# A change to a kernel

A Trainium2 kernel in raw Bass. Each change is traced through the code before it is run; then its result is given, and at the end why.

## The inputs

From the reference program:

~~~python
D_MODEL = 1024
BATCH = 1
SEQ = 256
DEPTH = 2
CHUNK = 64
HEAD_DIM = 64
N_Q_HEADS = 8
N_KV_HEADS = 2
ATTN_WIDTH = N_Q_HEADS * HEAD_DIM
KV_WIDTH = N_KV_HEADS * HEAD_DIM
WINDOW = 128
WINDOW_CHUNKS = WINDOW // CHUNK
ROPE_DIM = HEAD_DIM // 4
ROPE_THETA = 500000.0
CONV_WIDTH = D_MODEL // 2
CONV_KERNEL = 31
SSM_WIDTH = D_MODEL // 2
SSM_GROUP = 16
SSM_GROUPS = SSM_WIDTH // SSM_GROUP
SSM_STATE = 64
N_BRANCH = 3
D_FF = -(-8 * D_MODEL // (3 * 256)) * 256
EPS = 1e-6
DT_MIN = 1e-3
DT_MAX = 1e-1
NEG_INF = -1e30
OFF_K = ATTN_WIDTH
OFF_V = OFF_K + KV_WIDTH
OFF_CA = OFF_V + KV_WIDTH
OFF_CB = OFF_CA + CONV_WIDTH
OFF_SU = OFF_CB + CONV_WIDTH
OFF_G = OFF_SU + SSM_WIDTH
IN_WIDTH = OFF_G + N_BRANCH * D_MODEL
kernel_name = "hybrid_swa_conformer_s5_adaln_trunk"
~~~

The reference program's inputs, by name, type and shape:

~~~text
x: float32 [1, 256, 1024]
c: float32 [1, 1024]
positions: int32 [1, 256]
w_mod: float32 [2, 1024, 6144]
b_mod: float32 [2, 6144]
norm1_g: float32 [2, 1024]
w_in: float32 [2, 1024, 5376]
attn_sinks: float32 [2, 8]
w_attn_o: float32 [2, 512, 1024]
conv_dw_w: float32 [2, 31, 512]
conv_dw_b: float32 [2, 512]
conv_ln_g: float32 [2, 512]
conv_ln_b: float32 [2, 512]
conv_pw_w: float32 [2, 512, 1024]
ssm_a_re: float32 [2, 32, 64]
ssm_a_im: float32 [2, 32, 64]
ssm_log_dt: float32 [2, 32]
ssm_b_re: float32 [2, 32, 64, 16]
ssm_b_im: float32 [2, 32, 64, 16]
ssm_c_re: float32 [2, 32, 16, 64]
ssm_c_im: float32 [2, 32, 16, 64]
ssm_d: float32 [2, 512]
ssm_glu_a: float32 [2, 512, 1024]
ssm_glu_b: float32 [2, 512, 1024]
w_out: float32 [2, 1024, 1024]
norm2_g: float32 [2, 1024]
w_ffn_in: float32 [2, 1024, 5632]
w_ffn_out: float32 [2, 2816, 1024]
final_norm_g: float32 [1024]
~~~

## The kernel

This version passes the check below. Parts that the changes do not touch are left out, as marked.

~~~python
from contextlib import ExitStack
import numpy as np
import concourse.bass as bass
from concourse import mybir
ALU = mybir.AluOpType
ACT = mybir.ActivationFunctionType
F32 = mybir.dt.float32
F32R = mybir.dt.float32r
I32 = mybir.dt.int32
AX_X = mybir.AxisListType.X
P = 128
D = 1024
T = 256
DEPTH = 2
DK = D // P
# ... lines 16 to 20 left out
TAPS = 31
PAD = TAPS - 1
CW = 512
CT = CW // P
ST = 16
# ... lines 26 to 35 left out
ROUND = 12582912.0
# ... lines 37 to 39 left out
C2 = float(np.float32(np.round((TWO_PI - C1) * 2**22) / 2**22))
C3 = float(np.float32(TWO_PI - C1 - C2))
R_BMOD, R_N1, R_N2, R_DWB, R_LNG, R_LNB, R_D, R_ARE, R_AIM, R_FIN, R_C = 0, 48, 56, 64, 68, 72, 76, 80, 96, 112, 120
M_SH1, M_SC1, M_G1, M_SH2, M_SC2, M_G2 = 0, 8, 16, 24, 32, 40
# ... lines 44 to 50 stand in the diff
        names += [("fg", n), ("fu", n)]
        if n:
            names += [("fo", n - 1)]
    return names + [("fo", FK // 2 - 1)]
NAMES = block_names()
NB = len(NAMES)
AT = {name: i for i, name in enumerate(NAMES)}
N_UNITS = {"ao": 2, "cp": 2, "gla": 2, "glb": 2}
UNIT0 = [sum(N_UNITS.get(NAMES[j][0], 1) for j in range(i)) for i in range(NB + 1)]
BANK0 = [sum(N_UNITS.get(NAMES[j][0], 1) for j in range(i) if NAMES[j][0] != "fo") for i in range(NB + 1)]
# ... lines 61 to 67 stand in the diff
SSM_Y_AT = {SSM_PAIRS[4 * n + 3] + 4: n for n in range(2)}
SSM_SPLIT_AT = SSM_PAIRS[7] + 4
ROPE_Q_AT, ROPE_K_AT = 8, 9
SCORES_AT = {11 + 3 * r: r for r in range(4)}
PROBS_AT = {t + 2: r for t, r in SCORES_AT.items()}
# ... lines 73 to 94 stand in the diff
    return (mi // NB) * UNITS + UNIT0[mi % NB + 1]
def plan_loads():
    items = [("mod", 0, 0, k) for k in range(DK)]
    for l in range(DEPTH):
        for i in range(NB):
            items += [("mod", *m) for m in mods_at(l, i)]
            items.append(("main", l, i))
    count, slot_of, landed, after = [0] * N_RAW, {}, {}, {}
    owner = [None] * N_RAW
    for n, item in enumerate(items):
        s = n % N_RAW
        count[s] += 16 * (N_LOADS.get(NAMES[item[2]][0], 1) if item[0] == "main" else 1)
# ... lines 107 to 113 left out
for _e in ("pool", "dve"):
    for _n, _m in enumerate([(l, i) for l in range(DEPTH) for i in range(NB) if lo_engine(i) == _e]):
        LO_NO[_m] = _n
UNIT_OF = [(l, i, n) for l in range(DEPTH) for i in range(NB) if NAMES[i][0] != "fo" for n in range(N_UNITS.get(NAMES[i][0], 1))]
# ... lines 118 to 125 left out
def trunk(nc, A, out):
    with ExitStack() as ctx:
# ... lines 128 to 131 left out
        bank = [ctx.enter_context(nc.psum_tensor(f"bank{n}", [P, 512], F32)) for n in range(8)]
        b_mod, b_y = bank[2], bank[3]
# ... lines 134 to 145 left out
        ctab = sb("ctab", [P, ST, T])
        stab = sb("stab", [P, ST, T])
        m = sb("m", [P, 4, T])
        prod = [sb(f"prod{n}", [P, 4, T]) for n in range(2)]
        u_ssm = sb("u_ssm", [P, CT, T])
        ys = u_ssm
        uc = sb("uc", [P, CT, PAD + T])
        yc = sb("yc", [P, CT, T])
# ... lines 154 to 166 left out
        ident = sb("ident", [P, P])
        ones = sb("ones", [P, P])
        rot = sb("rot", [P, P])
        consts = sb("consts", [P, 16])
        rows = prod[1][:, 0, 0:P]
        ldt = sb("ldt", [ST, 2])
        ldtr = prod[1][0:ST, 0, P:2 * P]
        taps = prod[0][0:TAPS, 0:2, :].rearrange("p a b -> p (a b)")
        vec = [sb(f"vec{l}", [P, P]) for l in range(DEPTH)]
        ldv = [sb(f"ldv{l}", [P, ST]) for l in range(DEPTH)]
        tapv = [sb(f"tapv{l}", [P, CT, TAPS]) for l in range(DEPTH)]
        sink = sb("sink", [P, DEPTH, NQ])
# ... lines 179 to 183 left out
        small = sb("small", [P, 24, ST])
# ... lines 185 to 189 left out
        csrc = prod[1][:, 2:4, :].rearrange("p a b -> p (a b)").rearrange("p (c n) -> p c n", c=CT)
        bl = sb("bl", [P, 2, CT, P])
        cl = sb("cl", [P, 3, CT, P])
# ... lines 193 to 200 left out
        s_rows = [sem(f"rows_landed{l}") for l in range(DEPTH)]
# ... lines 202 to 204 left out
        s_dve, s_act = sem("dve_step"), sem("act_step")
        s_out = sem("out_stored")
        ldt_spread, vec_tr, vec_cp, x_tr, x_cp, silu_c, c_ready = (
            sem(n) for n in "ldt_spread vec_tr vec_cp x_tr x_cp silu_c c_ready".split())
        mod_row, mod_tr, mod_ready = (
            sem(n) for n in "mod_row mod_tr mod_ready".split())
        sq_ready, stat_ready, rms_ready, h_ready, hhi_ready, hlo_ready = (
            sem(n) for n in "sq_ready stat_ready rms_ready h_ready hhi_ready hlo_ready".split())
        diag_ready, rinv_ready = sem("diag_ready"), sem("rinv_ready")
        u_ready, bu_ready, bu_used, prod_ready, y_ready, y_used, ys_hi, ys_lo = (
            sem(n) for n in "u_ready bu_ready bu_used prod_ready y_ready y_used ys_hi ys_lo".split())
# ... lines 216 to 227 left out
        rope_ang, rope_sin, rope_tab, tab_ang, tab_sin, tab_ready = (
            sem(n) for n in "rope_ang rope_sin rope_tab tab_ang tab_sin tab_ready".split())
# ... lines 230 to 235 left out
        def small_vectors(eng, l):
            for r0, n, name in ((R_BMOD, 48, "b_mod"), (R_N1, 8, "norm1_g"), (R_N2, 8, "norm2_g"), (R_DWB, 4, "conv_dw_b"),
                                (R_LNG, 4, "conv_ln_g"), (R_LNB, 4, "conv_ln_b"), (R_D, 4, "ssm_d")):
                eng.dma_start(rows[r0:r0 + n, :], A[name][l].rearrange("(r c) -> r c", c=P)).then_inc(s_rows[l], 16)
            for r0, name in ((R_ARE, "ssm_a_re"), (R_AIM, "ssm_a_im")):
                eng.dma_start(rows[r0:r0 + ST, :], A[name][l].rearrange("(s g) n -> s (g n)", g=2)).then_inc(s_rows[l], 16)
            eng.dma_start(rows[R_FIN:R_FIN + DK, :], A["final_norm_g"].rearrange("(r c) -> r c", c=P)).then_inc(s_rows[l], 16)
            eng.dma_start(rows[R_C:R_C + DK, :], A["c"].rearrange("b (r c) -> (b r) c", c=P)).then_inc(s_rows[l], 16)
            eng.dma_start(ldt[:, :], A["ssm_log_dt"][l].rearrange("(s g) -> s g", g=2)).then_inc(s_rows[l], 16)
            eng.dma_start(taps, A["conv_dw_w"][l]).then_inc(s_rows[l], 16)
# ... lines 246 to 253 left out
        def late_constants(eng):
            eng.dma_start(ones[:, :], A["c_ones"]).then_inc(s_const2, 16)
            eng.dma_start(rot[:, :], A["c_rot"]).then_inc(s_const2, 16)
            eng.dma_start(iota[:, :], A["c_iota"]).then_inc(s_const2, 16)
            eng.dma_start(posi, A["positions"].to_broadcast([P, T])).then_inc(s_const2, 16)
            eng.dma_start(sink[:, :, :], A["attn_sinks"].rearrange("(o l) q -> o l q", o=1).to_broadcast([P, DEPTH, NQ])).then_inc(s_const2, 16)
        @block.sync
# ... lines 261 to 266 stand in the diff
                k4 = dst.rearrange("p (k n) -> p k n", k=4)
                if kind in ("su", "ca", "cb", "ga", "gc", "gs", "kv"):
                    c0 = {"su": OFF_SU, "ca": OFF_CA, "cb": OFF_CB, "ga": OFF_G, "gc": OFF_G + D, "gs": OFF_G + 2 * D, "kv": OFF_K}[kind] + BC * n
                    return [(k8, by_k(w_in, l)[:, :, c0:c0 + BC])]
# ... lines 271 to 276 left out
                if kind in ("cp", "gla", "glb"):
                    w = A[{"cp": "conv_pw_w", "gla": "ssm_glu_a", "glb": "ssm_glu_b"}[kind]]
# ... lines 279 to 281 left out
                if kind in ("fg", "fu"):
# ... lines 283 to 285 left out
            for n, item in enumerate(ITEMS):
                was = AFTER[item]
                if was and was[0] == "main":
                    e = lo_engine(was[2])
                    sp.wait_ge(s_lo[e], LO_NO[(was[1], was[2])] + 1)
                elif was:
                    sp.wait_ge(s_modused, MOD_NO[was] + 1)
                dst = raw[SLOT[item]][:, :]
                if item[0] == "mod":
                    _, l, ng, k = item
                    sp.dma_start(dst, A["w_mod"][l, k * P:(k + 1) * P, ng * MODC:(ng + 1) * MODC]).then_inc(s_land[SLOT[item]], 16)
                else:
                    if item[1:] == (0, PREP_AT) and DEPTH > 1:
                        sp.wait_ge(gl_read, 4)
                        small_vectors(sp, 1)
                    for d, src in main(item[1], item[2], dst):
                        sp.dma_start(d, src).then_inc(s_land[SLOT[item]], 16)
                    if item[1] == 0 and DEPTH > 1 and item[2] == AT[("wo", 0)]:
                        sp.wait_ge(bc_src, 4)
                        b_and_c(sp, 1)
            for j in range(2):
                sp.wait_ge(fin_cp, 2 * j + 2)
                sp.dma_start(out[0, j * P:(j + 1) * P, :], h[:, 4 * j:4 * j + 4, :].rearrange("p a b -> p (a b)")).then_inc(s_out, 16)
            sp.wait_ge(s_out, 32)
        @block.tensor
        def _(pe):
# ... lines 312 to 316 left out
            def unit_bank(l, i, n=0):
                b = l * BANKS + BANK0[i] + n
                if b >= 2:
                    pl, pi, pn = UNIT_OF[b - 2]
                    kind, kn = NAMES[pi]
                    done, value = {
                        "su": (u_ready, 2 * pl + kn + 1), "q": (qk_ready, 3 * pl + kn + 1),
                        "kv": (qk_ready, 3 * pl + 3),
                        "cb": (sigb_ready, 2 * pl + kn + 1), "ca": (uc_ready, 2 * pl + kn + 1),
                        "ga": (gate_ready, 12 * pl + kn + 1), "gc": (gate_ready, 12 * pl + 5 + kn), "gs": (gate_ready, 12 * pl + 9 + kn),
                        "ao": (ao_read, 4 * pl + 2 * kn + pn + 1), "cp": (cp_read, 4 * pl + 2 * kn + pn + 1),
                        "glb": (glsig_ready, 4 * pl + 2 * kn + pn + 1), "gla": (gl_read, 4 * pl + 2 * kn + pn + 1),
                        "wo": (x_mid, 4 * pl + kn + 1), "fg": (silu_ready, NF * pl + kn + 1), "fu": (act_ready, NF * pl + kn + 1),
# ... lines 330 to 332 left out
            def mod_block(l, ng, k):
                item = ("mod", l, ng, k)
                pe.wait_ge(s_land[SLOT[item]], LANDED[item])
                if MOD_NO[item] == 0:
# ... lines 337 to 345 stand in the diff
                              start=(k == 0), stop=(k == DK - 1), skip_group_check=True)
                last.then_inc(s_modused, 1)
            def mod_columns(n):
                pe.wait_ge(mod_row, n + 1)
                for j in range(4):
                    last = mm(b_mod[:, 4 * j:4 * j + 4], modrow[:, j * P:(j + 1) * P], consts[:, 0:4], start=(j == 0), stop=(j == 3), skip_group_check=True)
                last.then_inc(mod_tr, 1)
            def mean_square(n):
                if n == 0:
                    pe.wait_ge(s_const2, 16 * 5)
                elif n % 2:
                    pe.wait_ge(y_used, n + 1)
                elif n < 2 * DEPTH:
                    pe.wait_ge(bc_cp, 4 * (n // 2 + 1))
                for k in range(DK):
                    if k % 2 == 0:
                        pe.wait_ge(sq_ready, 4 * n + k // 2 + 1)
                    for j in range(2):
                        last = mm(b_y[:, j:j + 1], h[:, k, j * P:(j + 1) * P], ones[:, 0:1], start=(k == 0 and j == 0), stop=(k == DK - 1), skip_group_check=True)
                last.then_inc(stat_ready, 1)
            def spread(n):
                pe.wait_ge(diag_ready, n + 1)
                mm(b_y[:, T:2 * T], ones[:, :], rinv[:, :], start=True, stop=True, skip_group_check=True).then_inc(rinv_ready, 1)
            def ssm_in(l, pair):
                n = l * ST + 2 * pair
# ... lines 371 to 381 left out
            def ssm_out(l, pair):
                n = l * ST + 2 * pair
# ... lines 384 to 386 left out
                if pair == 0:
                    pe.wait_ge(h_ready, H_PER_LAYER * l + DK)
                for c, w in enumerate((0, 2, 2, 1)):
                    for t in (2 * pair, 2 * pair + 1):
                        r = 32 * (t % 4)
                        half = (t // 4) % 2
                        last = mm(b_y[r:r + 32, half * T:(half + 1) * T], cl[:, w, t // 4, r:r + 32], prod[t % 2][:, c, :],
# ... lines 394 to 405 left out
            def v_transposes(l):
                for c, t0 in enumerate((0, CHUNK, P)):
                    last = nc.tensor.transpose(b_mod[:, c * P:(c + 1) * P], vT[:, t0:t0 + P], ident[:, :])
                last.then_inc(vt_ready, 1)
            def scores(l, r):
                n = 4 * l + r
                j, g = divmod(r, 2)
                p = slice(g * HEAD, (g + 1) * HEAD)
# ... lines 414 to 426 left out
            def probs_t(l, r):
# ... lines 428 to 433 left out
                for t in range(4):
                    last = nc.tensor.transpose(b_t[:, t * P:(t + 1) * P], pr[:, t, :], ident[:, :])
                last.then_inc(pt_ready, 1)
            def attend(l, r):
                n = 4 * l + r
                j, g = divmod(r, 2)
                p = slice(g * HEAD, (g + 1) * HEAD)
# ... lines 441 to 449 left out
            def conv_stat(l, n):
# ... lines 451 to 454 left out
                for c in range(CT):
                    last = mm(b_t[:, n * T:(n + 1) * T], ones[:, :], src[:, c, :], start=(c == 0), stop=(c == CT - 1), skip_group_check=True)
                last.then_inc(csum_ready if n == 0 else cvar_ready, 1)
            def bc_transposes(l, n):
# ... lines 459 to 469 stand in the diff
                last.then_inc(bc_tr, 1)
            def main_block(l, i, middle):
                kind, n = NAMES[i]
# ... lines 473 to 477 left out
                if n == 0 and kind in ("su", "wo", "fg"):
                    o = unit_bank(l, i)
                    for k in range(DK):
                        done = H_PER_LAYER * l + H0[kind] + (k // 2 if kind == "wo" else k) + 1
# ... lines 482 to 486 left out
                elif kind in ("ao", "cp", "gla", "glb"):
                    if n == 0 and kind != "gla":
                        pe.wait_ge({"ao": at_lo, "cp": c_lo, "glb": ys_lo}[kind], {"ao": 4 * (l + 1), "cp": l + 1, "glb": l + 1}[kind])
                    for half in range(2):
                        o = unit_bank(l, i, half)
                        for c in range(2):
                            cols = slice((2 * half + c) * P, (2 * half + c + 1) * P)
# ... lines 494 to 498 left out
                elif kind == "fo":
# ... lines 500 to 520 left out
                        if c == 0:
                            middle()
                    last.then_inc(s_unit, 1)
            def small_columns(l):
# ... lines 525 to 535 stand in the diff
                    rotate(l, 0)
                    rotate(l, 1)
                if t == ROPE_K_AT:
                    rotate(l, 2)
                    v_transposes(l)
                if t in PROBS_AT:
                    probs_t(l, PROBS_AT[t])
                if t in ATTEND_AT:
                    attend(l, ATTEND_AT[t])
                if t in SCORES_AT:
                    scores(l, SCORES_AT[t])
                if t in SSM_OUT_AT:
                    ssm_out(l, SSM_OUT_AT[t])
                if t in SSM_IN_AT:
                    ssm_in(l, SSM_IN_AT[t])
                if t in (CONV_MEAN_AT, CONV_VAR_AT):
                    conv_stat(l, int(t == CONV_VAR_AT))
# ... lines 553 to 555 left out
            pe.wait_ge(vec_cp, 1)
            for k in range(DK):
                for j in range(2):
                    last = nc.tensor.transpose(bank[4 + k // 2][:, (k % 2) * T + j * P:(k % 2) * T + (j + 1) * P],
                                               h[:, 4 * j + k // 2, (k % 2) * P:(k % 2 + 1) * P], ident[:, :])
                if k % 2:
                    last.then_inc(x_tr, 1)
            mean_square(0)
            for k in range(DK):
                if k >= 4:
                    bc_transposes(0, k - 4)
# ... lines 567 to 589 stand in the diff
                    last = nc.tensor.transpose(bank[4 + 2 * j + k // 4][:, (k % 4) * P:(k % 4 + 1) * P], x[:, k, j * P:(j + 1) * P], ident[:, :])
                    if k % 4 == 3:
                        last.then_inc(fin_tr, 1)
        @block.gpsimd
        def _(pool):
            for l in range(DEPTH):
                for i in range(NB):
# ... lines 597 to 602 left out
                    nc.gpsimd.tensor_tensor(wlo[mi % N_LO][:, :], raw[SLOT[("main", l, i)]][:, :], whi[mi % N_HI][:, :].bitcast(F32),
                                            ALU.subtract).then_inc(s_lo["pool"], 1)
        @block.scalar
        def _(act):
            step = Steps(s_act)
# ... lines 608 to 610 left out
            def hi(mi):
                if mi >= DEPTH * NB:
# ... lines 613 to 621 left out
            def norm(n):
                for c in range(4):
                    if n == 0:
                        act.wait_ge(x_cp, 4)
                    elif n % 2:
                        act.wait_ge(x_mid, 4 * (n // 2) + c + 1)
                        act.wait_ge(hlo_ready, H_PER_LAYER * (n // 2) + H0["fg"])
                    else:
                        act.wait_ge(x_next, 4 * (n // 2 - 1) + c + 1)
                    fn(h[:, 2 * c:2 * c + 2, :], x[:, 2 * c:2 * c + 2, :], ACT.Square).then_inc(sq_ready, 1)
                act.wait_ge(stat_ready, n + 1)
                fn(rt[:, :], b_y[:, 0:2], ACT.Sqrt, bias=consts[:, 7:8], scale=1.0 / D).then_inc(rms_ready, 1)
            def norm_hi(l, kind, shift):
                for k in range(DK):
                    act.wait_ge(h_ready, H_PER_LAYER * l + H0[kind] + k + 1)
                    fn(hhi[:, k, :], h[:, k, :], ACT.Identity, bias=modv[:, shift + k:shift + k + 1]).then_inc(hhi_ready, 1)
            def mix_hi(l, c):
                act.wait_ge(h_ready, H_PER_LAYER * l + H0["wo"] + c + 1)
                fn(hhi[:, 2 * c:2 * c + 2, :], h[:, 2 * c:2 * c + 2, :], ACT.Copy).then_inc(hhi_ready, 1)
            def mod_copy(n):
# ... lines 642 to 644 left out
                fn(modrow[:, :], b_mod[:, :], ACT.Copy).then_inc(mod_row, 1)
            def prep(l):
                act.wait_ge(vec_cp, l + 1)
                fn(small[:, 0, :], ldv[l][:, :], ACT.Exp).then_inc(prep_exp, 1)
# ... lines 649 to 652 left out
                fn(small[:, 7, :], small[:, 5, :], ACT.Sin, scale=0.5).then_inc(prep_sin, 1)
            def bc_copy(l, n):
                act.wait_ge(bc_tr, 4 * l + n + 1)
                src = b_y[:, :].rearrange("p (c s) -> p c s", c=CT)
                if n < 2:
                    fn(bl[:, n], src, ACT.Copy).then_inc(bc_cp, 1)
                elif n == 2:
                    fn(cl[:, 0], src, ACT.Copy)
                    fn(cl[:, 1], src, ACT.Copy, scale=-1.0).then_inc(bc_cp, 1)
                else:
                    fn(cl[:, 2], src, ACT.Copy, scale=-1.0).then_inc(bc_cp, 1)
            def table(l, n):
                q = slice(4 * n, 4 * n + 4)
# ... lines 666 to 671 stand in the diff
                if n:
                    act.wait_ge(pt_ready, n)
                for t in range(4):
                    fn(pr[:, t, :], b_s[:, t * KEYS:(t + 1) * KEYS], ACT.Exp, bias=nmx[:, t:t + 1], scale=HEAD ** -0.5, accum_out=den[:, t:t + 1])
# ... lines 676 to 679 left out
            def att_hi(l, r):
                j, g = divmod(r, 2)
                p = slice(g * HEAD, (g + 1) * HEAD)
                act.wait_ge(pv_ready, 4 * l + r + 1)
                fn(bhi[p, :, j * P:(j + 1) * P], b_t[p, :].rearrange("p (t q) -> p t q", t=4), ACT.Copy).then_inc(at_hi, 1)
            def conv_mean(l):
                act.wait_ge(csum_ready, l + 1)
                fn(mean[:, :], b_t[:, 0:T], ACT.Copy, scale=1.0 / CW).then_inc(mean_ready, 1)
                act.wait_ge(cent_ready, l + 1)
                fn(uc[:, :, 0:T], yc[:, :, :], ACT.Square).then_inc(csq_ready, 1)
            def conv_silu(l):
                act.wait_ge(cvar_ready, l + 1)
                fn(mean[:, :], b_t[:, T:2 * T], ACT.Sqrt, bias=consts[:, 7:8], scale=1.0 / CW).then_inc(cstd_ready, 1)
                act.wait_ge(cnorm_ready, l + 1)
                for c in range(CT):
                    last = fn(yc[:, c, :], yc[:, c, :], ACT.Silu, scale=vec[l][:, R_LNG + c:R_LNG + c + 1], bias=vec[l][:, R_LNB + c:R_LNB + c + 1])
# ... lines 696 to 699 left out
            def ssm_hi(l):
                act.wait_ge(y_used, 2 * (l + 1))
                act.wait_ge(s_unit, used(l * NB + AT[("cp", 1)]))
                fn(bhi[:, :, :], ys[:, :, :], ACT.Copy).then_inc(ys_hi, 1)
            def post(l, i):
                kind, n = NAMES[i]
                two = slice(2 * n, 2 * n + 2)
                if kind == "su":
                    fn(u_ssm[:, two, :], halves(unit(l, i)), ACT.Copy).then_inc(u_ready, 1)
                elif kind == "q":
                    fn(qT[:, two, :], halves(unit(l, i)), ACT.Copy).then_inc(qk_ready, 1)
                elif kind == "kv":
# ... lines 712 to 714 left out
                elif kind == "cb":
# ... lines 716 to 718 left out
                elif kind in ("ga", "gc", "gs"):
                    b = unit(l, i)
                    if kind != "ga":
                        act.wait_ge(ao_read if kind == "gc" else cp_read, 4 * l + n + 1)
                    fn(gate[:, two, :], halves(b), ACT.Sigmoid).then_inc(gate_ready, 1)
                elif kind == "glb":
# ... lines 725 to 729 left out
                elif kind == "fg":
# ... lines 731 to 735 left out
                elif kind == "fu":
# ... lines 737 to 741 left out
            def side(l, t):
                if t in PROBS_AT:
                    probs_copy(l, PROBS_AT[t])
                if t in ATTEND_AT:
                    att_hi(l, ATTEND_AT[t])
                if t in SCORES_AT:
                    softmax_exp(l, SCORES_AT[t])
                if t == CONV_MEAN_AT:
                    conv_mean(l)
                if t == CONV_VAR_AT:
# ... lines 752 to 758 stand in the diff
            act.wait_ge(vec_cp, 1)
            fn(cact[:, :], vec[0][:, R_C:R_C + DK], ACT.Silu).then_inc(silu_c, 1)
            prep(0)
            for n in range(4):
                act.wait_ge(x_tr, n + 1)
                fn(x[:, 2 * n:2 * n + 2, :], halves(bank[4 + n][:, :]), ACT.Copy).then_inc(x_cp, 1)
            norm(0)
# ... lines 766 to 781 stand in the diff
                            prep(l + 1)
                        if i in BC_TR_AT:
                            bc_copy(l + 1, BC_TR_AT[i])
                        if i in TABLE_AT:
                            table(l + 1, TABLE_AT[i])
                    if (l, i) == (0, 1):
                        act.wait_ge(rope_ang, 1)
                        fn(sinr[:, :], tmp[:, 0, :], ACT.Sin)
                        fn(cosr[:, :], tmp[:, 0, :], ACT.Sin, scale=0.5).then_inc(rope_sin, 1)
                    if l == 0 and i in FIRST_TABLE_AT:
                        table(0, FIRST_TABLE_AT[i])
                    post(l, i)
                    if NAMES[i][0] == "gla":
                        for half in range(2):
                            mix_hi(l, 2 * NAMES[i][1] + half)
                    if NAMES[i] == ("wo", 3):
                        norm(2 * l + 1)
                        norm_hi(l, "fg", M_SH2)
                norm(2 * l + 2)
                if l + 1 < DEPTH:
                    norm_hi(l + 1, "su", M_SH1)
            for n in range(4):
                act.wait_ge(fin_tr, n + 1)
                if n == 0:
                    act.wait_ge(stat_ready, 2 * DEPTH + 1)
                fn(h[:, 2 * n:2 * n + 2, :], halves(bank[4 + n][:, :]), ACT.Copy).then_inc(fin_cp, 1)
        @block.vector
        def _(dve):
            step = Steps(s_dve)
            V = nc.vector
            def then(ins):
                dve.wait_ge(s_dve, step(ins))
# ... lines 814 to 819 left out
            def lo(mi):
                if mi >= DEPTH * NB or lo_engine(mi % NB) != "dve":
# ... lines 822 to 825 left out
                V.tensor_tensor(wlo[mi % N_LO][:, :], raw[SLOT[("main", *divmod(mi, NB))]][:, :], whi[mi % N_HI][:, :].bitcast(F32),
                                ALU.subtract).then_inc(s_lo["dve"], 1)
# ... lines 828 to 830 left out
            def reduce_angle(dst, src, k):
                then(V.tensor_scalar(k, src, 1.0 / TWO_PI, ROUND, ALU.mult, ALU.add))
                then(V.tensor_scalar(k, k, ROUND, None, ALU.subtract))
                then(V.scalar_tensor_tensor(out=dst, in0=k, scalar=-C1, in1=src, op0=ALU.mult, op1=ALU.add))
                then(V.scalar_tensor_tensor(out=dst, in0=k, scalar=-C2, in1=dst, op0=ALU.mult, op1=ALU.add))
                then(V.scalar_tensor_tensor(out=dst, in0=k, scalar=-C3, in1=dst, op0=ALU.mult, op1=ALU.add))
                return V.tensor_scalar(dst, dst, PI_LOW, -PI_LOW, ALU.min, ALU.max)
            def prep(l):
                a_re, a_im = vec[l][:, R_ARE:R_ARE + ST], vec[l][:, R_AIM:R_AIM + ST]
# ... lines 840 to 851 left out
                then(tt(d1, d1, d2, ALU.add))
# ... lines 853 to 856 left out
                then(V.tensor_scalar(cs, cs, -2.0, 1.0, ALU.mult, ALU.add))
                then(tt(nre, mag, cs, ALU.mult))
                then(V.tensor_scalar(nre, nre, 1.0, None, ALU.subtract))
# ... lines 860 to 862 left out
                then(tt(t1, t1, t2, ALU.add))
# ... lines 864 to 866 left out
                then(tt(t1, t1, t2, ALU.subtract))
                then(tt(fim, t1, d2, ALU.mult))
            def bc_source(l, n):
# ... lines 870 to 872 left out
                if n < 2:
# ... lines 874 to 877 left out
                    a, b, op = (0, 1, ALU.subtract) if n == 0 else (1, 0, ALU.add)
# ... lines 879 to 882 left out
                    for g in range(2):
                        p = slice(g * HEAD, (g + 1) * HEAD)
# ... lines 885 to 890 left out
                        last = V.tensor_scalar(csrc[:, :, g * HEAD:(g + 1) * HEAD], cn[:, n - 2], consts[:, 4 + g:5 + g], None, ALU.mult)
                last.then_inc(bc_src, 1)
            def table(l, n):
                k = yc[:, :, :]
# ... lines 895 to 908 stand in the diff
                c0 = 16 * ng
                V.tensor_tensor(modv[:, c0:c0 + 16].rearrange("p (q j) -> p j q", q=4), b_mod[:, 0:16].rearrange("p (j q) -> p j q", q=4),
                                vec[l][:, c0:c0 + 16].rearrange("p (q j) -> p j q", q=4), ALU.add).then_inc(mod_ready, 1)
                dve.wait_ge(mod_ready, n + 1)
                if ng != 1:
                    s, m0, r0 = (scale1, M_SC1, R_N1) if ng == 0 else (scale2, M_SC2, R_N2)
                    then(V.scalar_tensor_tensor(out=s[:, :], in0=modv[:, m0:m0 + DK], scalar=1.0, in1=vec[l][:, r0:r0 + DK], op0=ALU.add, op1=ALU.mult))
            def norm_root(n):
                dve.wait_ge(rms_ready, n + 1)
                then(V.reciprocal(rt[:, :], rt[:, :]))
                for j in range(2):
                    last = V.tensor_scalar(rinv[:, j * P:(j + 1) * P], ident[:, :], rt[:, j:j + 1], None, ALU.mult)
                last.then_inc(diag_ready, 1)
                dve.wait_ge(rinv_ready, n + 1)
            def norm(l, kind, n, s, shift):
                norm_root(n)
                h0 = H_PER_LAYER * l + H0[kind]
                for k in range(DK + 2):
                    if k < DK:
                        V.scalar_tensor_tensor(out=h[:, k, :], in0=x[:, k, :], scalar=s[:, k:k + 1], in1=b_y[:, T:2 * T],
                                               op0=ALU.mult, op1=ALU.mult).then_inc(h_ready, 1)
                    if k >= 2:
                        j = k - 2
                        dve.wait_ge(hhi_ready, h0 + j + 1)
                        V.scalar_tensor_tensor(out=hlo[:, j, :], in0=h[:, j, :], scalar=modv[:, shift + j:shift + j + 1], in1=hhi[:, j, :].bitcast(F32),
                                               op0=ALU.add, op1=ALU.subtract).then_inc(hlo_ready, 1)
            def mix_lo(l, c):
                dve.wait_ge(hhi_ready, H_PER_LAYER * l + H0["wo"] + c + 1)
                q = slice(2 * c, 2 * c + 2)
                V.tensor_tensor(hlo[:, q, :], h[:, q, :], hhi[:, q, :].bitcast(F32), ALU.subtract).then_inc(hlo_ready, 1)
            def rope(l, c):
# ... lines 940 to 943 left out
                step(V.tensor_tensor(rtmp[:, 0:w, :], src, rows4(sinr[:, :], w), ALU.mult))
                then(V.tensor_tensor(q, q, rows4(cosr[:, :], w), ALU.mult))
                V.tensor_tensor(q, q, rtmp[:, 0:w, :], ALU.add).then_inc(rope_ready, 1)
                dve.wait_ge(rope_ready, 3 * l + c + 1)
            def v_copy(l):
                dve.wait_ge(vt_ready, l + 1)
                V.tensor_copy(vv[:, :, :], b_mod[:, 0:3 * P].rearrange("p (c d) -> p c d", c=3)).then_inc(v_ready, 1)
            def softmax_max(l, r):
# ... lines 952 to 960 left out
                step(V.tensor_tensor(esink[:, :], sk, mx[:, :], ALU.subtract))
                V.tensor_scalar(nmx[:, :], mx[:, :], -1.0, None, ALU.mult).then_inc(mx_ready, 1)
            def softmax_norm(l, r):
                dve.wait_ge(ex_ready, 4 * l + r + 1)
                then(V.tensor_tensor(den[:, :], den[:, :], esink[:, :], ALU.add))
                then(V.reciprocal(rden[:, :], den[:, :]))
                V.tensor_tensor(pr[:, :, :], pr[:, :, :], bcast(rden[:, :], KEYS), ALU.mult).then_inc(pr_ready, 1)
            def att_lo(l, r):
                j, g = divmod(r, 2)
                p = slice(g * HEAD, (g + 1) * HEAD)
                dve.wait_ge(at_hi, 4 * l + r + 1)
                V.tensor_tensor(blo[p, :, j * P:(j + 1) * P], b_t[p, :].rearrange("p (t q) -> p t q", t=4),
                                bhi[p, :, j * P:(j + 1) * P].bitcast(F32), ALU.subtract).then_inc(at_lo, 1)
            def ssm(l, t):
                n = l * ST + t
# ... lines 976 to 981 stand in the diff
                V.tensor_tensor(m[:, 2:4, :], bu, sn, ALU.mult).then_inc(bu_used, 1)
                dve.wait_ge(bu_used, n + 1)
                step(V.tensor_tensor(m[:, 0, :], m[:, 0, :], m[:, 3, :], ALU.add))
                step(V.tensor_tensor(m[:, 1, :], m[:, 1, :], m[:, 2, :], ALU.subtract))
                dve.wait_ge(s_dve, step.n - 1)
                step(V.tensor_tensor_scan(m[:, 0, :], r, m[:, 0, :], 0.0, ALU.mult, ALU.add))
                dve.wait_ge(s_dve, step.n - 1)
                then(V.tensor_tensor_scan(m[:, 1, :], r, m[:, 1, :], 0.0, ALU.mult, ALU.add))
# ... lines 990 to 994 left out
            def ssm_y(l, half):
                n = 2 * l + half
                dve.wait_ge(y_ready, 8 * (n + 1))
                for c in range(2):
                    k = 2 * half + c
                    last = V.scalar_tensor_tensor(out=ys[:, k, :], in0=u_ssm[:, k, :], scalar=vec[l][:, R_D + k:R_D + k + 1],
                                                  in1=b_y[:, c * T:(c + 1) * T], op0=ALU.mult, op1=ALU.add)
                last.then_inc(y_used, 1)
            def conv(l, pair, seg):
                for k in range(4 * seg, min(4 * seg + 4, TAPS)):
                    for c in (2 * pair, 2 * pair + 1):
                        w = tapv[l][:, c, k:k + 1]
                        if k == 0:
                            last = V.tensor_scalar(yc[:, c, :], uc[:, c, 0:T], w, vec[l][:, R_DWB + c:R_DWB + c + 1], ALU.mult, ALU.add)
                        else:
                            dve.wait_ge(s_dve, step.n - 1)
                            last = V.scalar_tensor_tensor(out=yc[:, c, :], in0=uc[:, c, k:k + T], scalar=w, in1=yc[:, c, :], op0=ALU.mult, op1=ALU.add)
                        if (k, c) == (TAPS - 1, CT - 1):
                            last.then_inc(conv_ready, 1)
                        else:
                            step(last)
            def conv_center(l):
                dve.wait_ge(mean_ready, l + 1)
                V.tensor_tensor(yc[:, :, :], yc[:, :, :], rows4(mean[:, :], 4), ALU.subtract).then_inc(cent_ready, 1)
            def conv_norm(l):
# ... lines 1020 to 1023 left out
                V.tensor_tensor(blo[:, :, :], yc[:, :, :], bhi[:, :, :].bitcast(F32), ALU.subtract).then_inc(c_lo, 1)
            def ssm_lo(l):
                dve.wait_ge(ys_hi, l + 1)
                V.tensor_tensor(blo[:, :, :], ys[:, :, :], bhi[:, :, :].bitcast(F32), ALU.subtract).then_inc(ys_lo, 1)
            def post(l, i):
                kind, n = NAMES[i]
# ... lines 1030 to 1034 left out
                elif kind in ("ao", "cp", "gla"):
                    for half in range(2):
                        c = 2 * (2 * n + half)
                        q = slice(c, c + 2)
                        v = 4 * l + 2 * n + half + 1
                        b = halves(unit(l, i, half))
                        if half == 0 and n == 0:
                            dve.wait_ge(gate_ready, 12 * l + {"ao": 4, "cp": 8, "gla": 12}[kind])
                        if kind == "ao":
                            V.tensor_tensor(h[:, q, :], b, gate[:, q, :], ALU.mult).then_inc(ao_read, 1)
                        elif kind == "cp":
                            V.tensor_tensor(tmp[:, :, :], b, gate[:, q, :], ALU.mult).then_inc(cp_read, 1)
                            dve.wait_ge(cp_read, v)
                            then(V.tensor_tensor(h[:, q, :], h[:, q, :], tmp[:, :, :], ALU.add))
                        else:
# ... lines 1050 to 1053 left out
                            V.tensor_tensor(h[:, q, :], h[:, q, :], tmp[:, :, :], ALU.add).then_inc(h_ready, 1)
                            dve.wait_ge(h_ready, H_PER_LAYER * l + H0["wo"] + 2 * n + half + 1)
                            mix_lo(l, 2 * n + half)
                elif kind == "wo":
                    b = unit(l, i)
                    for c in range(2):
                        k = 2 * n + c
                        last = V.scalar_tensor_tensor(out=x[:, k, :], in0=b[:, c * T:(c + 1) * T], scalar=modv[:, M_G1 + k:M_G1 + k + 1],
                                                      in1=x[:, k, :], op0=ALU.mult, op1=ALU.add)
                    last.then_inc(x_mid, 1)
                elif kind == "fu":
                    b = unit(l, i)
                    a = slice(2 * (n % 2), 2 * (n % 2) + 2)
# ... lines 1067 to 1070 left out
                    V.tensor_tensor(blo[:, a, :], gate[:, a, :], bhi[:, a, :].bitcast(F32), ALU.subtract).then_inc(act_lo, 1)
                elif kind == "fo" and n == NF - 1:
                    for k in range(DK):
# ... lines 1074 to 1078 left out
                        last = V.scalar_tensor_tensor(out=x[:, k, :], in0=bank[4 + k // 2][:, (k % 2) * T:(k % 2 + 1) * T],
                                                      scalar=modv[:, M_G2 + k:M_G2 + k + 1], in1=x[:, k, :], op0=ALU.mult, op1=ALU.add)
                        if k % 2:
                            last.then_inc(x_next, 1)
            def small_vectors_in(l):
# ... lines 1084 to 1092 stand in the diff
                    rope(l, 1)
                if t == ROPE_K_AT:
                    rope(l, 2)
                    v_copy(l)
                if t - 1 in SCORES_AT:
                    softmax_norm(l, SCORES_AT[t - 1])
                if t in ATTEND_AT:
                    att_lo(l, ATTEND_AT[t])
                if t in SCORES_AT:
                    softmax_max(l, SCORES_AT[t])
                if t in SSM_Y_AT:
                    ssm_y(l, SSM_Y_AT[t])
                if t == SSM_SPLIT_AT:
                    ssm_lo(l)
                if t == CONV_MEAN_AT:
                    conv_center(l)
                if t in SSM_AT:
                    ssm(l, SSM_AT[t])
                if t in CONV_AT:
                    conv(l, *CONV_AT[t])
                if t == CONV_VAR_AT:
                    conv_norm(l)
            small_vectors_in(0)
            dve.wait_ge(silu_c, 1)
            V.tensor_copy(cact32[:, :, :], bcast(cact[:, :], 32)).then_inc(c_ready, 1)
            prep(0)
# ... lines 1119 to 1127 stand in the diff
            norm(0, "su", 0, scale1, M_SH1)
            for l in range(DEPTH):
                for i in range(NB):
                    for n in mod_ends_at(l, i - 2):
# ... lines 1132 to 1134 left out
                    side(l, 2 * i)
                    side(l, 2 * i + 1)
                    if (l, i) == (0, 1):
# ... lines 1138 to 1141 left out
                        then(V.tensor_scalar(cosr[:, :], cosr[:, :], -2.0, 1.0, ALU.mult, ALU.add))
                    if l + 1 < DEPTH:
                        if i == PREP_AT - 1:
                            small_vectors_in(l + 1)
                        if i == PREP_AT:
                            prep(l + 1)
                        if i in BC_AT:
# ... lines 1149 to 1159 stand in the diff
                        norm(l, "fg", 2 * l + 1, scale2, M_SH2)
                if l + 1 < DEPTH:
                    norm(l + 1, "su", 2 * l + 2, scale1, M_SH1)
            norm_root(2 * DEPTH)
            for k in range(DK):
                V.scalar_tensor_tensor(out=x[:, k, :], in0=x[:, k, :], scalar=vec[0][:, R_FIN + k:R_FIN + k + 1], in1=b_y[:, T:2 * T],
                                       op0=ALU.mult, op1=ALU.mult).then_inc(fin_ready, 1)
_INS = ("x", "c", "positions", "w_mod", "b_mod", "norm1_g", "w_in", "attn_sinks", "w_attn_o", "conv_dw_w", "conv_dw_b",
        "conv_ln_g", "conv_ln_b", "conv_pw_w", "ssm_a_re", "ssm_a_im", "ssm_log_dt", "ssm_b_re", "ssm_b_im", "ssm_c_re",
        "ssm_c_im", "ssm_d", "ssm_glu_a", "ssm_glu_b", "w_out", "norm2_g", "w_ffn_in", "w_ffn_out", "final_norm_g")
def constants():
# ... lines 1171 to 1185 left out
    return {"c_ident": np.eye(P, dtype=np.float32), "c_small": small, "c_ones": np.ones((P, P), np.float32), "c_rot": rot,
# ... lines 1187 to 1197 left out
~~~

## The check

Each version is built for the chip and then run in the instruction-level simulator with its race detector on. The run must end, and the outputs must be finite and agree with the reference within bounds. A version can fail by a data race, a semaphore race, a deadlock, NaN or inf, wrong values, a read of memory that it has not written, or a refusal by the build. The simulator fills memory that was never written with NaN and refuses most reads of bytes that still belong to an earlier tile.

## Change 1, to the kernel above

~~~diff
--- before.py
+++ after.py
@@ -44,7 +44,7 @@
 def block_names():
     names = [("su", 0), ("q", 0), ("q", 1), ("kv", 0), ("cb", 0), ("ca", 0), ("cb", 1), ("ca", 1)]
     names += [("ga", n) for n in range(4)] + [("ao", 0), ("ao", 1)]
-    names += [("gc", 0), ("gc", 1), ("gc", 2), ("su", 1), ("gc", 3), ("cp", 0), ("cp", 1)]
+    names += [("gc", 0), ("su", 1), ("gc", 1), ("gc", 2), ("gc", 3), ("cp", 0), ("cp", 1)]
     names += [("gs", n) for n in range(4)] + [("glb", 0), ("gla", 0), ("glb", 1), ("gla", 1)]
     names += [("wo", n) for n in range(4)]
     for n in range(FK // 2):
@@ -61,7 +61,7 @@
 UNITS, BANKS = UNIT0[NB], BANK0[NB]
 NF = FK // 2
 H_PER_LAYER, H0 = 2 * DK + 4, {"su": 0, "wo": DK, "fg": DK + 4}
-SSM_PAIRS = [2, 6, 10, 14, 36, 39, 42, 45]
+SSM_PAIRS = [2, 6, 10, 14, 34, 38, 41, 44]
 SSM_IN_AT = {t: n for n, t in enumerate(SSM_PAIRS)}
 SSM_OUT_AT = {t + 4: n for n, t in enumerate(SSM_PAIRS)}
 SSM_AT = {t + 2 * c: 2 * n + c for n, t in enumerate(SSM_PAIRS) for c in range(2)}
@@ -73,22 +73,32 @@
 ATTEND_AT = {t + 3: r for t, r in SCORES_AT.items()}
 CONV_AT = {18 + n: divmod(n, 8) for n in range(16)}
 CONV_MEAN_AT, CONV_VAR_AT = 34, 36
-MOD_AT = {5 + n: (1, n) for n in range(DK)} | {15 + n: (2, n) for n in range(DK)}
+MOD_AT = {0: {5 + 3 * (n // 2) + n % 2: (1, n) for n in range(DK)} | {18 + 3 * (n // 2) + n % 2: (2, n) for n in range(DK)},
+          1: {6 + 3 * n: (2, n) for n in range(DK)}}
 PREP_AT = AT[("fg", 1)]
-NEXT_MOD_AT = {PREP_AT + 3 * n: (0, n) for n in range(DK)}
+NORM_MODS = 3
+NEXT_THIRDS = [(ng, k) for ng in range(2) for k in range(DK)]
+NEXT_MOD_AT = {PREP_AT + 2 + 2 * n: NEXT_THIRDS[NORM_MODS + n] for n in range(2 * DK - 2 * NORM_MODS)}
 BC_AT = {PREP_AT + 1 + 3 * n: n for n in range(4)}
 BC_TR_AT = {i + 2: n for i, n in BC_AT.items()}
 TABLE_AT = {PREP_AT + 13 + 4 * n: n for n in range(4)}
-FIRST_TABLE_AT = {2: 1, 5: 2, 8: 3}
+FIRST_TABLE_AT = {2: 3}
 N_LOADS = {"q": 4, "ao": 2}
 N_RAW, N_HI, N_LO = 4, 3, 2
 AHEAD = 2
-LO_POOL = (3, 26)
+LO_POOL = tuple(range(0, 36))
 def lo_engine(i):
-    return "pool" if LO_POOL[0] <= i < LO_POOL[1] else "dve"
+    return "pool" if i in LO_POOL else "dve"
 def mods_at(l, i):
-    found = [(l, *MOD_AT[i])] if i in MOD_AT else []
-    return found + ([(l + 1, *NEXT_MOD_AT[i])] if i in NEXT_MOD_AT and l + 1 < DEPTH else [])
+    found = [(l, *MOD_AT[min(l, 1)][i])] if i in MOD_AT[min(l, 1)] else []
+    if l and i == 0:
+        found = [(l, *m) for m in NEXT_THIRDS[-NORM_MODS:]]
+    if l + 1 < DEPTH:
+        if NAMES[i] == ("fg", 0):
+            found = [(l + 1, *m) for m in NEXT_THIRDS[:NORM_MODS]]
+        elif i in NEXT_MOD_AT:
+            found.append((l + 1, *NEXT_MOD_AT[i]))
+    return found
 def mod_ends_at(l, i):
     return [3 * m[0] + m[1] for m in mods_at(l, i) if m[2] == DK - 1] if i >= 0 else []
 def used(mi):
@@ -261,6 +271,7 @@
         def _(sp):
             sp.dma_start(ident[:, :], A["c_ident"]).then_inc(s_const, 16)
             sp.dma_start(consts[:, :], A["c_small"]).then_inc(s_const, 16)
+            small_vectors(sp, 0)
             def main(l, i, dst):
                 kind, n = NAMES[i]
                 k8 = dst.rearrange("p (k n) -> p k n", k=DK)
@@ -337,9 +348,7 @@
                     pe.wait_ge(c_ready, 1)
                 elif k == 0:
                     pe.wait_ge(mod_ready, MOD_NO[item] // DK)
-                    if ng == 0:
-                        pe.wait_ge(vec_cp, l + 1)
-                    if ng == 1:
+                    if ng == (2 if l else 1):
                         pe.wait_ge(v_ready, l + 1)
                 for q in range(4):
                     last = mm(b_mod[32 * q:32 * q + 32, :], cact32[:, k, :], raw[SLOT[item]][:, q * 512:(q + 1) * 512],
@@ -459,11 +468,10 @@
                 pe.wait_ge(bc_src, 4 * l + n + 1)
                 if n:
                     pe.wait_ge(bc_cp, 4 * l + n)
+                elif l:
+                    pe.wait_ge(vec_cp, l + 1)
                 else:
-                    if l:
-                        pe.wait_ge(h_ready, H_PER_LAYER * l)
-                    else:
-                        pe.wait_ge(rms_ready, 1)
+                    pe.wait_ge(rms_ready, 1)
                 for c in range(CT):
                     src = bsrc[:, 4 * c:4 * c + 4, :].rearrange("p a b -> p (a b)") if n < 2 else csrc[:, c, :]
                     last = nc.tensor.transpose(b_y[:, c * P:(c + 1) * P], src, ident[:, :])
@@ -525,11 +533,11 @@
                 pe.wait_ge(s_rows[l], 16 * N_ROWS)
                 pe.wait_ge(ldt_spread, l + 1)
                 if l:
-                    pe.wait_ge(mod_ready, 3 * l)
-                nc.tensor.transpose(b_mod[:, 0:P], rows, ident[:, :])
-                nc.tensor.transpose(b_mod[:, P:P + ST], ldtr, ident[0:ST, 0:ST])
+                    pe.wait_ge(h_ready, H_PER_LAYER * l)
+                nc.tensor.transpose(b_y[:, 0:P], rows, ident[:, :])
+                nc.tensor.transpose(b_y[:, P:P + ST], ldtr, ident[0:ST, 0:ST])
                 for c in range(CT):
-                    last = nc.tensor.transpose(b_mod[:, 256 + c * 32:256 + c * 32 + TAPS], taps[:, c * P:(c + 1) * P], ident[0:TAPS, 0:TAPS])
+                    last = nc.tensor.transpose(b_y[:, 256 + c * 32:256 + c * 32 + TAPS], taps[:, c * P:(c + 1) * P], ident[0:TAPS, 0:TAPS])
                 last.then_inc(vec_tr, 1)
             def side(l, t):
                 if t == ROPE_Q_AT:
@@ -567,23 +575,33 @@
                 mod_block(0, 0, k)
             mod_columns(0)
             spread(0)
+            def behind_norm(l, i):
+                n = 2 * l + (NAMES[i][0] == "fg")
+                mods = mods_at(l, i)
+                if n:
+                    mean_square(n)
+                    for m3 in mods[:2]:
+                        mod_block(*m3)
+                    spread(n)
+                    for m3 in mods[2:]:
+                        mod_block(*m3)
             for l in range(DEPTH):
                 for i in range(NB):
                     for n in mod_ends_at(l, i - 2):
                         mod_columns(n)
-                    for m3 in mods_at(l, i):
-                        mod_block(*m3)
+                    if NAMES[i] in (("su", 0), ("fg", 0)):
+                        behind_norm(l, i)
+                    else:
+                        for m3 in mods_at(l, i):
+                            mod_block(*m3)
                     side(l, 2 * i)
                     if i == PREP_AT - 1 and l + 1 < DEPTH:
                         small_columns(l + 1)
                     if l + 1 < DEPTH and i in BC_TR_AT:
                         bc_transposes(l + 1, BC_TR_AT[i])
-                    if NAMES[i] == ("fg", 0):
-                        mean_square(2 * l + 1)
-                        spread(2 * l + 1)
                     main_block(l, i, lambda: side(l, 2 * i + 1))
-                mean_square(2 * l + 2)
-                spread(2 * l + 2)
+            mean_square(2 * DEPTH)
+            spread(2 * DEPTH)
             for j in range(2):
                 for k in range(DK):
                     pe.wait_ge(fin_ready, k + 1)
@@ -666,6 +684,9 @@
                 act.wait_ge(tab_ang, 4 * l + n + 1)
                 fn(stab[:, q, :], m[:, :, :], ACT.Sin, scale=2 * PI_LOW)
                 fn(ctab[:, q, :], m[:, :, :], ACT.Sin, scale=PI_LOW).then_inc(tab_sin, 1)
+                act.wait_ge(tab_sin, 4 * l + n + 1)
+                act.wait_ge(s_act, step(fn(ctab[:, q, :], ctab[:, q, :], ACT.Square)))
+                fn(ctab[:, q, :], ctab[:, q, :], ACT.Identity, scale=-2.0, bias=ones[:, 0:1]).then_inc(tab_ready, 1)
             def softmax_exp(l, r):
                 n = 4 * l + r
                 act.wait_ge(mx_ready, n + 1)
@@ -752,7 +773,6 @@
                     conv_silu(l)
                 if t == SSM_SPLIT_AT:
                     ssm_hi(l)
-            small_vectors(act, 0)
             load_x(act)
             b_and_c(act, 0)
             late_constants(act)
@@ -766,16 +786,18 @@
             table(0, 0)
             for n in range(4):
                 bc_copy(0, n)
+            table(0, 1)
+            table(0, 2)
             for mi in range(AHEAD):
                 hi(mi)
             mod_copy(0)
             norm_hi(0, "su", M_SH1)
             for l in range(DEPTH):
                 for i in range(NB):
+                    side(l, 2 * i)
                     hi(l * NB + i + AHEAD)
                     for n in mod_ends_at(l, i):
                         mod_copy(n)
-                    side(l, 2 * i)
                     side(l, 2 * i + 1)
                     if l + 1 < DEPTH:
                         if i == PREP_AT:
@@ -895,14 +917,8 @@
                 if l or n:
                     dve.wait_ge(tab_sin, 4 * l + n)
                 then(V.tensor_tensor(m[:, :, :], rows4(iota[:, :], 4), bcast(small[:, 9, 4 * n:4 * n + 4], T), ALU.mult))
-                then(V.tensor_scalar(k, m[:, :, :], ROUND, None, ALU.add))
-                then(V.tensor_scalar(k, k, ROUND, None, ALU.subtract))
+                then(V.tensor_scalar(k, m[:, :, :], ROUND, ROUND, ALU.add, ALU.subtract))
                 V.tensor_tensor(m[:, :, :], m[:, :, :], k, ALU.subtract).then_inc(tab_ang, 1)
-            def table_cos(l, n):
-                q = slice(4 * n, 4 * n + 4)
-                dve.wait_ge(tab_sin, 4 * l + n + 1)
-                then(V.tensor_tensor(ctab[:, q, :], ctab[:, q, :], ctab[:, q, :], ALU.mult))
-                then(V.tensor_scalar(ctab[:, q, :], ctab[:, q, :], -2.0, 1.0, ALU.mult, ALU.add))
             def mod_vectors(l, ng):
                 n = 3 * l + ng
                 dve.wait_ge(mod_tr, n + 1)
@@ -976,6 +992,8 @@
                 cs, sn = rows4(ctab[:, t, :], 2), rows4(stab[:, t, :], 2)
                 r = small[:, 3, t:t + 1].to_broadcast([P, T])
                 pd = prod[t % 2]
+                if t % 4 == 0:
+                    dve.wait_ge(tab_ready, 4 * l + t // 4 + 1)
                 dve.wait_ge(bu_ready, n + 1)
                 bu = halves(b_bu[t % 2][:, :])
                 step(V.tensor_tensor(m[:, 0:2, :], bu, cs, ALU.mult))
@@ -1084,9 +1102,9 @@
                 dve.wait_ge(s_rows[l], 16 * N_ROWS)
                 V.tensor_copy(ldtr.rearrange("s (g n) -> s g n", g=2), bcast(ldt[:, :], HEAD)).then_inc(ldt_spread, 1)
                 dve.wait_ge(vec_tr, l + 1)
-                V.tensor_copy(vec[l][:, :], b_mod[:, 0:P])
-                V.tensor_copy(ldv[l][:, :], b_mod[:, P:P + ST])
-                V.tensor_copy(tapv[l][:, :, :], b_mod[:, 256:384].rearrange("p (c k) -> p c k", c=CT)[:, :, 0:TAPS]).then_inc(vec_cp, 1)
+                V.tensor_copy(vec[l][:, :], b_y[:, 0:P])
+                V.tensor_copy(ldv[l][:, :], b_y[:, P:P + ST])
+                V.tensor_copy(tapv[l][:, :, :], b_y[:, 256:384].rearrange("p (c k) -> p c k", c=CT)[:, :, 0:TAPS]).then_inc(vec_cp, 1)
             def side(l, t):
                 if t == ROPE_Q_AT:
                     rope(l, 0)
@@ -1119,9 +1137,10 @@
             dve.wait_ge(s_const2, 16 * 5)
             then(V.tensor_copy(tmp[:, 1, :], posi))
             table(0, 0)
-            table_cos(0, 0)
             for n in range(4):
                 bc_source(0, n)
+            table(0, 1)
+            table(0, 2)
             for mi in range(AHEAD):
                 lo(mi)
             mod_vectors(0, 0)
@@ -1149,11 +1168,8 @@
                             bc_source(l + 1, BC_AT[i])
                         if i in TABLE_AT:
                             table(l + 1, TABLE_AT[i])
-                        if i - 1 in TABLE_AT:
-                            table_cos(l + 1, TABLE_AT[i - 1])
                     if l == 0 and i in FIRST_TABLE_AT:
                         table(0, FIRST_TABLE_AT[i])
-                        table_cos(0, FIRST_TABLE_AT[i])
                     lo(l * NB + i + AHEAD)
                     post(l, i)
                     if NAMES[i] == ("wo", 3):
~~~

### Trace

Step 1. The diff, hunk by hunk.
- `block_names`: su1 moves from index 17 to 15.
- `SSM_PAIRS`: the last four become 34, 38, 41, 44.
- `MOD_AT` becomes per-layer. `NORM_MODS`, `NEXT_THIRDS`, `FIRST_TABLE_AT = {2: 3}`, `LO_POOL` 0..35 and `mods_at` change the item order over the 4 `raw` slots.
- sync: `small_vectors(sp, 0)` arrives from scalar.
- `mod_block`: the vec_cp wait goes, and the v_ready wait moves to ng 2 for layer 1.
- `bc_transposes`: waits vec_cp instead of h_ready.
- `small_columns`: b_mod becomes b_y, with an h_ready wait.
- PE loop: `behind_norm` mixes mod blocks with `mean_square` and `spread`.
- scalar `table`: two more ops on ctab, and `tab_ready`.
- scalar loop: `side(l, 2 * i)` goes before `hi`; tables 1 and 2 move to the prologue.
- vector: the ROUND ops fuse, `table_cos` is removed, `ssm` waits `tab_ready` when t % 4 == 0, and the copies read b_y.

Step 2. Indices. su0, q0, q1, kv, cb0, ca0, cb1, ca1 are 0..7; ga 8..11; ao 12, 13; gc0 14, su1 15, gc1..3 16..18; cp 19, 20; gs 21..24; glb and gla 25..28; wo 29..32; fg0 33, fu0 34, fg1 35 = PREP_AT. NF = 11, so NB = 66.

Step 3. SSM schedule. DVE visits are 2, 4, 6, 8, 10, 12, 14, 16, then 34, 36, 38, 40, 41, 43, 44, 46; all distinct. su1 is posted at i = 15 and pair 4 starts at t = 34 (i = 17). Could the spacing of 3 stall? DVE at t = 44 may need prod[0], freed by the `ssm_out` of pair 6 at t = 45, in the middle of PE block 22. That block's unit bank waits for cp1 half 1, posted by DVE at i = 20. No cycle. The half-1 output is read at t = 48, before glb0 at i = 25.

Step 4. b_y in `small_columns`. For l = 1 it waits `h_ready` 20, the last norm read of b_y[:, T:2T] in layer 0. The copies end in `vec_cp`, and `bc_transposes(1, 0)` waits vec_cp 2. For l = 0, `pe.wait_ge(vec_cp, 1)` precedes `mean_square(0)`. Ordered.

Step 5. b_mod without the vec_cp wait. Layer 1's ng 0 begins at (0, 33) with `mod_ready` 3, which DVE gives at i = 30 (the ng 2 end is at 28). ng 1 ends at (1, 0), its columns are written and read at i = 2, and `v_transposes(1)` writes b_mod at t = 9. DVE's ssm at t = 4 follows that read on the vector queue, behind its own `mod_ready` wait. PE's link to it lies in `ssm_in` or `rotate`, whose waits are left out, so no fault is rested there. The v_ready wait at ng 2, i = 6, covers the next overwrite.

Step 6. modv reuse. Layer 1's ng 0 overwrites columns 0..15 at (0, 47), after layer 0's norm has finished with them. Its ng 1 overwrites 16..31 at (1, 2), after wo and norm fg of layer 0. Each norm waits on `hhi_ready`, so ACT's bias reads are over.

Step 7. Table buffers. `table_cos` held `dve.wait_ge(tab_sin, 4 * l + n + 1)`, and so kept DVE from going on while ACT's two Sins read all of `m`. What replaces it? Inside `table`, the wait is for the previous table (`4 * l + n`). Inside `ssm`, it is `if t % 4 == 0: dve.wait_ge(tab_ready, 4 * l + t // 4 + 1)`.
- Tables 0 to 2, prologue: each later table waits for the earlier one's tab_sin. After table(0, 2), norm(0) waits `hhi_ready`, which ACT increments after its own `table(0, 2)`. Ordered.
- Layer 1 tables at i = 48, 52, 56, 60: each next one waits on tab_sin, and norm(1, "su") waits hhi_ready after the last. Ordered.
- table(0, 3) at i = 2: DVE's last op writes `m[:, :, :]` and increments tab_ang. `lo(4)` is pool's and does nothing on DVE. Block 2 is q1, whose printed post is on scalar. DVE then enters i = 3, `side(0, 6)`, hence `ssm(0, 2)`.

Step 8. `ssm(0, 2)`: t = 2, 2 % 4 is not 0, so no tab_ready wait. Next is `dve.wait_ge(bu_ready, 3)`, then `step(V.tensor_tensor(m[:, 0:2, :], bu, cs, ALU.mult))`. ACT may not yet have run `fn(stab[:, q, :], m[:, :, :], ACT.Sin, ...)` of table 3.

Does bu_ready carry the order through PE? bu_ready 3 comes from `ssm_in(0, 1)` at t = 6, before block 3. PE has by then run block 2, whose unit bank (b = 2) waits for `u_ready` 1, ACT's post of block 0. ACT's table 3 comes later, in its i = 2, after `side(0, 4)` and `hi(4)`, and `hi(4)` depends on block 4's weights. PE's block 2 uses hi(2), issued by ACT at i = 0. The left-out lines of `ssm_in` would have to wait on a semaphore of ACT's i = 2 after the Sins; its inputs (bl, u_ssm) give no such reason. The engines are independent processors ordered only through semaphores, as the Trainium skill's architecture page states, so the read of `m` by ACT and its overwrite by DVE are unordered. The first tab_ready wait covering table 3 is at t = 12.

Step 9. `raw` slots near the norms. Items run m0, m1, m2, M33, M34 at (0, 33). With N_RAW = 4, M34 takes m0's slot, and SP waits `s_modused` for m0. PE runs m0 in `behind_norm` after `mean_square(1)`, which waits sq_ready 5. ACT issues that in norm(1) at the end of i = 32, after `hi(34)` in the same trip. `hi`'s wait lines are left out, but it must read landed M34. So ACT waits for SP, SP for PE, and PE for ACT. The same ring closes with M(1,1), whose slot held the first of three mods at (1, 0), and hi(67) at (0, 65). A hang follows if the run gets there.

Step 10. Remaining places. `ones[:, 0:1]` as bias is ordered by tab_ang after DVE's s_const2 wait. The Square and Identity on ctab are separated by a wait on s_act. The fused ROUND add and subtract stay fp32. The ctab slice for t = 12..15 is guarded by tab_ready 4.

Step 11. Weighing. Two faults stand. The hang belongs to blocks 32 and 33. The unordered pair on `m` belongs to blocks 2 and 3 of layer 0, far earlier, and the race detector should report it there. The forecast is a data race on `m` first, with the slot ring as the second and later fault.

Verdict before the run: it fails with a data race (chance of passing: 4 in 100).

### Result

The version failed with a data race.

~~~text
RaceCondition: Single-core race (core 0)
WRITE(m) without proper synchronization with prior op READ(m) which is Activation instruction #62, but this WRITE is only synchronized with Activation instructions through #58.
Prior Instruction I-8384 : ACT Activation out=[dt.float32@ctab_set+3072:[[4096, 128], [1, 1024]]] in=[dt.float32@m_set:[[1024, 128], [1, 1024]], 0, 3.141592502593994, 0] func=ActivationFunctionType.Sin  update:S[tab_sin]++1
Current Instruction I-9509 : DVE TensorTensor wait:S[bu_ready]>=3 out=[dt.float32@m_set:[[1024, 128], [1, 512]]] in=[dt.float32@bank4_set:[[512, 128], [1, 512]], dt.float32@ctab_set+512:[[4096, 128], [0, 2], [1, 256]]] op=AluOpType.mult  update:S[dve_step]++1
~~~

## Trying a fix

Steps 7 and 8 name it: I-8384 is table 3's second Sin, and I-9509 is `ssm(0, 2)` writing `m` behind `bu_ready` 3 only. DVE must wait for `tab_sin` 4 after that table. Step 9's slot ring needs one mod block before each `mean_square`.

~~~diff
--- before.py
+++ after.py
@@ -580,6 +580,8 @@
                 mods = mods_at(l, i)
                 if n:
+                    for m3 in mods[:1]:
+                        mod_block(*m3)
                     mean_square(n)
-                    for m3 in mods[:2]:
+                    for m3 in mods[1:2]:
                         mod_block(*m3)
                     spread(n)
@@ -1171,4 +1173,5 @@
                     if l == 0 and i in FIRST_TABLE_AT:
                         table(0, FIRST_TABLE_AT[i])
+                        dve.wait_ge(tab_sin, FIRST_TABLE_AT[i] + 1)
                     lo(l * NB + i + AHEAD)
                     post(l, i)
~~~

The wait for `tab_sin` 4 puts both Sins before the next write of `m`; ACT's table 3 needs nothing later from DVE. With the first mod block ahead of `mean_square`, M34 and M(1,1) get their slots before ACT's norm, and the second and third free the slots of later blocks. No count changes. The remaining risk is an ordering in left-out waits, or another fault that the early race hid. Chance of passing: 72 in 100.

The patched version passed the check.

The run confirms that the `tab_sin` 4 wait closes the race; the patched version was not run on a chip. It is a cure, giving up DVE's overlap with table 3's Sins, as `table_cos` did. The `behind_norm` hunk, not tested alone, rests on `hi`'s left-out waits. "one mod block before each `mean_square`" is too wide: `mean_square(0)`, `mean_square(3)` and `mean_square(4)` get none.

## Why change 1 failed

The rule comes from the Trainium skill's architecture page: engines are ordered only through semaphores. Before the change, `dve.wait_ge(tab_sin, 4 * l + n + 1)` in `table_cos` held DVE until both Sins had read `m`. The `tab_ready` wait under `if t % 4 == 0` skips index 2.

A chip could overwrite `m` under the Sin and corrupt the tables (not run).

The trace in hindsight. The forecast was right, and by the real cause. Steps 7 and 8 decided it.

Step 8 inferred, without seeing them, that the left-out lines of `ssm_in` do not carry the order; the message settles that they do not. Step 9's ring rests on unseen waits of `hi`, and no run showed it. It is likely real: with three mods M34 reuses the slot of m0. In the patched version PE runs m0 before `mean_square(1)`, so that ring cannot close. Step 5's PE link stays on left-out lines. Step 1 is wrong to list `FIRST_TABLE_AT` and `LO_POOL` among what changes the item order: `plan_loads` builds `items` from `mods_at` and the block order.

To carry over. When a helper that held an engine until another had finished reading a shared scratch buffer is removed, check that every later write of that buffer is still ordered after those reads, by its own wait or an earlier one, including at the loop indices that a conditional wait such as `if t % 4 == 0` skips.
